# A change to a kernel

A Trainium2 kernel in raw Bass. Each change is traced through the code before it is run; then its result is given, and at the end why.

## The inputs

From the reference program:

~~~python
D_MODEL = 1024
BATCH = 1
SEQ = 512
DEPTH = 1
DEC_BATCH = 1
DEC_SEQ = 256
PAST_LEN = 128
MIX_W = D_MODEL
ATT_W = MIX_W // 2
ATT_HEADS = 4
ATT_V_DIM = ATT_W // ATT_HEADS
ATT_QK_DIM = ATT_V_DIM // 2
ROT_DIM = ATT_QK_DIM // 4
ROPE_THETA = 500000.0
Q_BLOCK = 128
M_W = MIX_W - ATT_W
M_HEADS = 4
M_HEAD_DIM = M_W // M_HEADS
M_CHUNK = 128
CONV_K = 5
N_GATES = 4 * M_HEADS
SPLITS = (ATT_W, ATT_W, ATT_W, M_W, M_W, M_W, M_W, N_GATES)
PROJ_W = sum(SPLITS)
SPLIT_AT = tuple(sum(SPLITS[:j + 1]) for j in range(len(SPLITS) - 1))
PEER_HEADS = 8
PEER_QDIM = 256
PEER_HALF = PEER_QDIM // 2
N_KEYS = 128
N_EXPERTS = N_KEYS * N_KEYS
PEER_TOPK = 16
PEER_BLOCK = 128
PLE_DIM = 256
EPS = 1e-6
kernel_name = "hymba_diffattn_mlstm_peer_encoder"
_drawn_inputs = setup_inputs
def setup_inputs(seed: int = 0) -> dict:
    key = jax.random.key(seed)
    ks = jax.random.split(key, 24)
    f32 = jnp.float32
    nrm = lambda k, shape, scale: jax.random.normal(k, shape, f32) * scale
    gain = lambda k, shape: 1.0 + 0.02 * jax.random.normal(k, shape, f32)
    f_bias = jnp.linspace(3.0, 6.0, M_HEADS, dtype=f32)
    zb = jnp.zeros((M_HEADS,), f32)
    gate_off = jnp.stack([zb, f_bias, zb, f_bias])
    gate_bias = (0.1 * jax.random.normal(ks[6], (DEPTH, 4, M_HEADS), f32) + gate_off).reshape(DEPTH, N_GATES)
    return {
        "x_prompt": nrm(ks[0], (BATCH, SEQ, D_MODEL), 1.0),
        "x_sample": nrm(ks[1], (DEC_BATCH, DEC_SEQ, D_MODEL), 1.0),
        "p_prompt": nrm(ks[2], (DEPTH, BATCH, SEQ, PLE_DIM), 1.0),
        "p_sample": nrm(ks[3], (DEPTH, DEC_BATCH, DEC_SEQ, PLE_DIM), 1.0),
        "norm_mix": gain(ks[4], (DEPTH, D_MODEL)),
        "w_in": nrm(ks[5], (DEPTH, D_MODEL, PROJ_W), D_MODEL ** -0.5),
        "gate_bias": gate_bias,
        "conv_qk": nrm(ks[7], (DEPTH, CONV_K, 2 * M_W), CONV_K ** -0.5),
        "lambda_qk": nrm(ks[8], (DEPTH, 4, ATT_QK_DIM), 0.1),
        "attn_gain": gain(ks[9], (DEPTH, ATT_V_DIM)),
        "mlstm_gain": gain(ks[10], (DEPTH, M_W)),
        "w_out": nrm(ks[11], (DEPTH, MIX_W, D_MODEL), MIX_W ** -0.5),
        "norm_ffn": gain(ks[12], (DEPTH, D_MODEL)),
        "peer_wq": nrm(ks[13], (DEPTH, D_MODEL, PEER_HEADS * PEER_QDIM), D_MODEL ** -0.5),
        "peer_subkeys": nrm(ks[14], (DEPTH, PEER_HEADS, 2, N_KEYS, PEER_HALF), PEER_HALF ** -0.5),
        "peer_u": nrm(ks[15], (DEPTH, N_EXPERTS, D_MODEL), D_MODEL ** -0.5),
        "peer_v": nrm(ks[16], (DEPTH, N_EXPERTS, D_MODEL), PEER_HEADS ** -0.5),
        "norm_ple": gain(ks[17], (DEPTH, D_MODEL)),
        "ple_w_gate": nrm(ks[18], (DEPTH, D_MODEL, D_MODEL), D_MODEL ** -0.5),
        "ple_w_proj": nrm(ks[19], (DEPTH, PLE_DIM, D_MODEL), PLE_DIM ** -0.5),
        "norm_final": gain(ks[20], (D_MODEL,)),
    }
def setup_inputs(seed=0):
    import zlib
    import numpy as np
    out = dict(_drawn_inputs(seed))
    spreads = {}
    factors = {'attn_gain': 9.719,
     'mlstm_gain': 8.529,
     'norm_ffn': 9.068,
     'norm_ple': 64.0,
     'norm_final': 8.674}
    for name, (base, spread) in spreads.items():
        noise = np.random.default_rng([zlib.crc32(name.encode()), seed]).standard_normal(out[name].shape)
        drawn = base * np.exp(spread * noise) if base else spread * noise
        out[name] = __import__('jax').numpy.asarray(drawn.astype(out[name].dtype))
    for name, factor in factors.items():
        out[name] = (out[name] * factor).astype(out[name].dtype)
    return out
~~~

## The kernel

This version passes the check below. Parts that the changes do not touch are left out, as marked.

~~~python
from contextlib import ExitStack
import concourse.bass as bass
from concourse import mybir
ALU = mybir.AluOpType
ACT = mybir.ActivationFunctionType
AX = mybir.AxisListType
F32 = mybir.dt.float32
U32 = mybir.dt.uint32
BF16 = mybir.dt.bfloat16
P = 128
D = 1024
DC = D // P
NT = 6
TOK = NT * P
SEQS = [(0, 4), (4, 2)]
H = 4
HALF = 8
QK = 64
NGATE = 16
PH = 8
K16 = 16
NSLOT = PH * K16
EPS = 1e-6
LAM_INIT = 0.2
NEG = -3.0e38
NK = 128
TU = 8
ND = NT - 1
DTOK = ND * P
HALF_T = DTOK // 2
UNITS = P // TU
RING = 4
PART = 4 * TU
NBANK = 5
GRP = 4
NGRP = NK // GRP
U_FIRST = 4
PARTS = P // PART
TILE_STEPS = PARTS + 1
GATED_ROWS, PLAIN_ROWS = 5, 4
TILE_ROWS = PARTS * GATED_ROWS + PLAIN_ROWS
LAST_STEPS = NK // 4 - U_FIRST - ND * TILE_STEPS - 1
assert ND * TILE_ROWS + LAST_STEPS * PLAIN_ROWS == NSLOT
TOPK_STEPS = 48 + 2 + 25 + 10 + 1 + 2
BLOCKS = [("mq", 1536), ("mk", 2048), ("mv", 2560), ("mo", 3072), ("aq", 0), ("ak", 512), ("av", 1024)]
GATE0 = 3584
NIN = len(BLOCKS)
def hymba_layer(nc, x_a, x_b, pT_a, pT_b, norm_mix, w_in, gate_w, gate_b, conv_w, lambda_qk, attn_gain,
                mlstm_gain, w_out, norm_ffn, peer_wq, subkeysT, uT, peer_u, peer_v, norm_ple,
                ple_w_gate, ple_w_proj, norm_final, rope, y_a, y_b):
    ctx = ExitStack()
    with ctx:
        def sb(name, shape, dt=F32):
            return ctx.enter_context(nc.sbuf_tensor(name, shape, dt))
        def sem(name):
            return ctx.enter_context(nc.semaphore(name))
        WORDS = 48640
        arena = sb("arena", [P, WORDS])
        def view(at, *dims):
            n = 1
            for d in dims:
                n *= d
            assert at + n <= WORDS, (at, dims)
            v = arena[:, at:at + n]
            if len(dims) == 2:
                return v.rearrange("p (a b) -> p a b", a=dims[0])
            if len(dims) == 3:
                return v.rearrange("p (a b c) -> p a b c", a=dims[0], b=dims[1])
            return v
        X = view(0, NT, D)
        HT_AT = NT * D
        hT = view(HT_AT, DC, TOK)
        catT = hT
        W_AT = HT_AT + DC * TOK
        W = view(W_AT, 2, DC, 512)
        FREE = W_AT + 2 * DC * 512
# ... lines 77 to 113 left out
        G_AT = R1 + 6 * D
        gst = [view(G_AT + (2 + i) * NK * PART, NK, PART) for i in range(2)]
        X_AT = G_AT + NK * P
# ... lines 117 to 119 left out
        S_AT = X_AT + DC * TOK
        now = view(S_AT, 2 * PH * P)
        cand = view(S_AT + 2048, PH, K16 * K16)
        onehot = view(S_AT + 4096, NSLOT, K16)
        hn2 = view(S_AT, 2, D)
        junk2 = view(S_AT + 2 * D, D)
        wbc2 = view(S_AT + 3 * D, D)
        O_AT = S_AT + 6144
        oh = view(O_AT, 2 * TU, 2, NK)
        gst_a = view(O_AT + 4096, 2, DTOK)
        E_AT = O_AT + 4096 + 2 * DTOK
        xn = view(E_AT, D)
        rows = [view(E_AT + D, D), view(X_AT + DC * DTOK, D)]
        u_rows = rows + [view(G_AT + (GRP + i) * D, D) for i in range(2)]
        v_rows_now = rows + [view(R1 + i * D, D) for i in range(2)]
# ... lines 135 to 196 left out
        kp = [0]
        def peer_tiny(*dims, dt=F32):
            n = 1
            for d in dims:
                n *= d
            v = pk[:, kp[0]:kp[0] + n]
            kp[0] += n
            assert kp[0] <= 2740
            if dt != F32:
                v = v.bitcast(dt)
            if len(dims) == 2:
                v = v.rearrange("p (a b) -> p a b", a=dims[0])
            elif len(dims) == 3:
                v = v.rearrange("p (a b c) -> p a b c", a=dims[0], b=dims[1])
            return v
        topv = peer_tiny(PH, 2, K16)
        topi = peer_tiny(PH, 2, K16, dt=U32)
        topf = peer_tiny(PH, 2, K16)
        bestv = peer_tiny(PH, K16)
        bestc = peer_tiny(PH, K16, dt=U32)
        rank_u = peer_tiny(NSLOT, dt=U32)
        rank = peer_tiny(NSLOT)
        e1 = peer_tiny(NSLOT)
        e2 = peer_tiny(NSLOT)
        gate = peer_tiny(NSLOT)
        eT = peer_tiny(3, P)
        iota_f = peer_tiny(NK)
        idx = peer_tiny(NSLOT, dt=U32)
        idx_now = peer_tiny(RING, dt=U32)
        gate0 = peer_tiny(NSLOT)
        dots = peer_tiny(NSLOT)
        coef = peer_tiny(NSLOT)
# ... lines 229 to 231 left out
        ps = ctx.enter_context(nc.psum_tensor("ps", [P, 8, 512], F32))
# ... lines 233 to 237 left out
        made = sem("made")
        mk = sem("mk")
        N = {k: {e: sem(f"{k}_{e}") for e in ("ssq", "var", "rstd", "hn", "trans", "hT")}
# ... lines 241 to 262 left out
        score_ready, score_out, now_ready = sem("score_ready"), [sem("score_out0"), sem("score_out1")], sem("now_ready")
        x_split = sem("x_split")
        u_ready = [sem(f"u_ready{i}") for i in range(4)]
        uh_done, u_split = sem("uh_done"), sem("u_split")
        up_done = sem("up_done")
        gelu_done = sem("gelu_done")
        ga_out = [sem("ga_out0"), sem("ga_out1")]
        chosen, tab_trans, tab_done, gate_ready = sem("chosen"), sem("tab_trans"), sem("tab_done"), sem("gate_ready")
        oh_ready = sem("oh_ready")
        g_mm, g_evac = sem("g_mm"), sem("g_evac")
        g_out = [sem("g_out0"), sem("g_out1")]
        x_done, weighed = sem("x_done"), sem("weighed")
        held = {e: sem(f"held_{e}") for e in ("dve", "pool", "act")}
        idx_ready, idx_staged = sem("idx_ready"), sem("idx_staged")
        row_ready = [sem(f"row_ready{i}") for i in range(RING)]
# ... lines 278 to 291 left out
        def seq_of(t):
            return SEQS[0] if t < 4 else SEQS[1]
        def x_rows(t):
            src = x_a if t < 4 else x_b
            r = (t - seq_of(t)[0]) * P
            return src[r:r + P, :]
        def row_of(w):
            return w.rearrange("(a n) -> a n", a=1).to_broadcast([P, D])
        scr_s = nc.dram_tensor("scr_scores", (NT, P, 2 * PH, P), F32, kind="Internal").ap()
        scr_a = nc.dram_tensor("scr_gelu", (NK, P, DTOK), F32, kind="Internal").ap()
        scr_g = nc.dram_tensor("scr_gates", (ND * PARTS, P, NK, PART), F32, kind="Internal").ap()
        v_rows = peer_v.rearrange("(a b) d -> a b d", b=NK)
        def wait_for(eng, signal, value):
            eng.wait_ge(signal, value)
            if not isinstance(value, int):
                eng.sem_inc(held[{nc.vector.engine: "dve", nc.gpsimd.engine: "pool", nc.scalar.engine: "act"}[eng.engine]], 1)
# ... lines 308 to 312 left out
        PROJ_ENDS = (8, 16, 22, 28, 34, 40, 46)
        def block_read(n):
            if n < NIN:
                return proj_done, PROJ_ENDS[n]
            if n < PQ0:
                return out_done, NT * (n - NIN + 1)
            return pq_done, 4 * (n - PQ0 + 1)
# ... lines 320 to 334 left out
        def _(sp):
            def load_block(n):
                if 2 <= n < PG0:
                    sp.wait_ge(*block_read(n - 2))
                sp.dma_start(W[:, n % 2], w_blocks[n].rearrange("(c p) n -> p c n", p=P)).then_inc(w_ready[n % 2], 16)
# ... lines 340 to 351 left out
            sp.wait_ge(N["mix"]["hn"], NT)
            sp.dma_start(lq, lambda_qk.rearrange("(o a) b -> o a b", o=1).to_broadcast([P, 4, QK])).then_inc(lam_ready, 16)
            for n in range(2, NIN + 2):
                load_block(n)
# ... lines 356 to 364 left out
            for n in range(NIN + 2, PG0):
                load_block(n)
            sp.wait_ge(ps_done, 2 * PH)
            sp.wait_ge(x_split, 2)
            with sp.Fori(0, NK // 4) as i:
# ... lines 370 to 372 left out
            def load_v(g, b):
                sp.wait_ge(vl_done, g * GRP + GRP)
                sp.dma_start(vf[:, b], v_rows[:, bass.ds(g * GRP, GRP), :]).then_inc(v_ready[b], 16)
            def load_weights(g, b):
                sp.wait_ge(act_done, g * GRP + GRP)
                sp.dma_start(af[b], scr_a[bass.ds(g * GRP, GRP)].rearrange("k p n -> p k n")).then_inc(ga_ready[b], 16)
                sp.dma_start(gf[b], scr_g[:, :, bass.ds(g * GRP, GRP)].rearrange("s p k n -> p s (k n)")).then_inc(ga_ready[b], 16)
# ... lines 380 to 386 left out
            load_weights(0, 0)
            sp.wait_ge(up_done, NK + 2)
            for b in range(2):
                sp.wait_ge(ga_out[b], 16 * NK // 2 + 16)
            load_weights(1, 1)
            with sp.Fori(1, NGRP // 2) as i:
# ... lines 393 to 412 left out
        def _(pool):
            g = nc.gpsimd
            g.memset(ident[:], 0.0).then_inc(mk, 1)
            g.iota(iota16, pattern=[[1, K16]], base=0, channel_multiplier=0,
                   allow_small_or_imprecise_dtypes=True).then_inc(mk, 1)
            g.iota(iota_f, pattern=[[1, NK]], base=0, channel_multiplier=0,
                   allow_small_or_imprecise_dtypes=True).then_inc(mk, 1)
            pool.wait_ge(mk, 3)
            g.affine_select(out=ident[:], in_=ident[:], compare_op=ALU.not_equal, fill=1.0, base=0,
                            pattern=[[-1, P]], channel_multiplier=1).then_inc(made, 1)
            g.memset(preA[:, :, 0:2], 0.0).then_inc(made, 1)
            g.memset(preA[:, :, 514:516], 0.0).then_inc(made, 1)
            g.memset(preB[:, :, 0:2], 0.0).then_inc(made, 1)
            g.memset(preB[:, :, 258:260], 0.0).then_inc(made, 1)
            g.memset(vm[:, :, :, P:P + 1], 1.0).then_inc(made, 1)
            pool.wait_ge(N["mix"]["hn"], NT)
            pool.sem_inc(row_used, RING)
            g.memset(sel, 0.0).then_inc(mk, 1)
            pool.wait_ge(mk, 4)
            for i in range(2 * H):
                row = 32 * (i // H) + i % H
                g.affine_select(out=sel[:, i], in_=sel[:, i], compare_op=ALU.not_equal, fill=-1.0,
                                base=-row, pattern=[[0, P]], channel_multiplier=1).then_inc(made, 1)
            for h in range(H):
                for j in range(NT):
                    for d in range(2):
                        pool.wait_ge(w_exp, 2 * NT * h + 2 * j + d + 1)
                        t0, n = seq_of(j)
                        o = (j - t0) * P
# ... lines 442 to 445 left out
            for q in range(2 * PH):
                pool.wait_ge(ps_copied, q + 1)
                pool.dma_start(scr_s[:, :, q].rearrange("t p n -> p t n"), sst[:, q % 2]).then_inc(score_out[q % 2], 16)
            pool.sem_inc(u_split, 4)
            pool.sem_inc(vl_done, 2 * GRP)
            def split_u(i, k):
                n = i * 4 + k
                wait_for(pool, uh_done, n + 1)
                src = uf[:, k].rearrange("p (c n) -> p c n", c=DC)
                g.tensor_tensor(ul[k % 2], src, uh[k % 2], ALU.subtract).then_inc(u_split, 1)
            def gather(table, into, r, slot, first):
                wait_for(pool, row_used, r + 1)
                g.tensor_copy(idx_now[:, slot:slot + 1], idx[:, bass.ds(r - first, 1)]).then_inc(idx_staged, 1)
                wait_for(pool, idx_staged, r + 1)
                g.indirect_dma_start(out=into[slot], out_offset=None, in_=table,
                                     in_offset=bass.IndirectOffsetOnAxis(ap=idx_now[:, slot:slot + 1], axis=0),
                                     ).then_inc(row_ready[slot], 16)
            with pool.Fori(0, U_FIRST) as i:
                for k in range(4):
                    split_u(i, k)
            pool.wait_ge(idx_ready, 1)
            def step(i, row, first_slot, n_rows):
                for k in range(4):
                    split_u(i, k)
                    for j in range(k * n_rows // 4, (k + 1) * n_rows // 4):
                        gather(peer_u, u_rows, row + j, (first_slot + j) % RING, 0)
# ... lines 472 to 480 left out
            def split_v(n, b, k):
                wait_for(pool, vh_done, n + 1)
                g.tensor_tensor(vbf[:, b, 1, k], vf[:, b, k], vbf[:, b, 0, k], ALU.subtract).then_inc(vl_done, 1)
            for k in range(GRP):
                split_v(k, 0, k)
            pool.wait_ge(up_done, NK + 2)
            for k in range(RING):
                gather(peer_v, v_rows_now, NSLOT + k, k, NSLOT)
# ... lines 489 to 497 left out
        def _(pe):
            def norm_transposes(k):
                for t in range(NT):
                    pe.wait_ge(N[k]["hn"], t + 1)
                    for half in range(2):
                        n = 2 * t + half
                        if n >= 2:
                            pe.wait_ge(N[k]["hT"], n - 1)
                        src = (hn if k == "mix" else hn2)[:, t % 2]
                        for c in range(4):
                            mm = nc.tensor.transpose(ps[:, half, c * P:(c + 1) * P],
                                                     src[:, (4 * half + c) * P:(4 * half + c + 1) * P], ident[:])
                        mm.then_inc(N[k]["trans"], 1)
            def contract(out, lhs, rhs, n=DC):
                for c in range(n):
                    mm = nc.tensor.matmul(out, lhs(c), rhs(c), start=(c == 0), stop=(c == n - 1))
                return mm
# ... lines 515 to 523 left out
            def bank_free(g):
                if g < 4:
                    pe.wait_ge(gates_copied, 4)
                else:
                    pe.wait_ge(proj_copied, g - 3)
            def qk_transposes(u):
                pe.wait_ge(rope_done, u + 1)
                if u >= 1:
                    pe.wait_ge(qk_copied, u)
                for c in range(4):
                    mm = nc.tensor.transpose(ps[:, 5, c * P:(c + 1) * P], stg[:, u % 2, c * P:(c + 1) * P], ident[:])
                mm.then_inc(qk_trans, 1)
# ... lines 536 to 561 left out
            def broadcast(h):
                if h >= 1:
                    pe.wait_ge(w_exp, 2 * NT * h)
                for d in range(2):
                    nc.tensor.matmul(ps[:, 2 * d, :], sel[:, d * H + h], gates["M"][:, 0:512], start=True, stop=True)
                    mm = nc.tensor.matmul(ps[:, 1, 256 * d:256 * d + 256], sel[:, d * H + h], gates["M"][:, 512:TOK],
                                          start=True, stop=True)
                mm.then_inc(bc_done, 1)
            def products(h, j):
                n = NT * h + j
                t0, nt = seq_of(j)
                if n == 0:
                    pe.wait_ge(silu_done, 2 * H)
                else:
                    pe.wait_ge(ws_ready, n)
                nc.tensor.matmul(ps[:, 3, 0:nt * P], mT[:, H + h, j * P:(j + 1) * P],
                                 mT[:, h, t0 * P:(t0 + nt) * P], start=True, stop=True).then_inc(s_done, 1)
# ... lines 579 to 619 left out
            def scores_of(m):
                h, t = divmod(m, NT)
                t0, nt = seq_of(t)
                if m >= 2:
                    pe.wait_ge(prob_exp, 2 * (m - 1))
                for c in range(2):
                    mm = nc.tensor.matmul(ps[:, 2 * (m % 2) + c, 0:nt * P], aT[QK * c:QK * c + QK, h, t * P:(t + 1) * P],
                                          aT[QK * c:QK * c + QK, H + h, t0 * P:(t0 + nt) * P], start=True, stop=True)
                mm.then_inc(sc_done, 1)
            def turn(m):
                nt = seq_of(m % NT)[1]
                pe.wait_ge(comb_done, m + 1)
                if m >= 2:
                    pe.wait_ge(combT_done, m - 1)
                for c in range(nt):
                    mm = nc.tensor.transpose(ps[:, 4 + m % 2, c * P:(c + 1) * P], comb[:, m % 2, c * P:(c + 1) * P], ident[:])
                mm.then_inc(ctr_done, 1)
            def values(m):
                h, t = divmod(m, NT)
                t0, nt = seq_of(t)
                pe.wait_ge(combT_done, m + 1)
                if m >= 2:
                    pe.wait_ge(att_done, m - 1)
                contract(ps[:, 6 + m % 2, 0:P], lambda c: combT[:, m % 2, c * P:(c + 1) * P],
                         lambda c: av[:, t0 + c, h * P:(h + 1) * P], nt).then_inc(att_mm, 1)
# ... lines 645 to 648 left out
            MU = NT * H
# ... lines 650 to 690 left out
                def score(q):
                    pe.wait_ge(pq_copied, q + 1)
                    if q >= 1:
                        pe.wait_ge(ps_copied, q)
                    for t in range(NT):
                        mm = nc.tensor.matmul(ps[:, 6 + t // 4, (t % 4) * P:(t % 4 + 1) * P], qT[:, q % 2, t * P:(t + 1) * P],
                                              subk[:, q, :], start=True, stop=True)
                    mm.then_inc(ps_done, 1)
# ... lines 699 to 703 left out
            def up(n, k):
                pe.wait_ge(u_split, n + 5)
                pe.wait_ge(gelu_done, n + 1)
                for c in range(DC):
                    for w, x in ((uh, xh), (uh, xl), (ul, xh)):
                        for b in range(2):
                            mm = nc.tensor.matmul(ps[:, 2 * (k % 2) + b, 0:HALF_T], w[k % 2][:, c, :],
                                                  x[:, c, b * HALF_T:(b + 1) * HALF_T],
                                                  start=(c == 0 and w is uh and x is xh),
                                                  stop=(c == DC - 1 and w is ul))
                mm.then_inc(up_done, 1)
            def gate_matrices(n, k):
                pe.wait_ge(oh_ready, n + 1)
                pe.wait_ge(g_evac, n + 1)
                for i in range(TU):
                    s = TU * (k % 2) + i
                    mm = nc.tensor.matmul(ps[:, 4 + 2 * (k % 2) + i // 4, (i % 4) * P:(i % 4 + 1) * P],
                                          oh[:, s, 0], oh[:, s, 1], start=True, stop=True)
                mm.then_inc(g_mm, 1)
            def turn_tables(t):
                pe.wait_ge(gate_ready, t + 2)
                pe.wait_ge(g_evac, t * 16 + 2)
                for i, e in enumerate((e1, e2, gate)):
                    mm = nc.tensor.transpose(ps[:, 4, i * P:(i + 1) * P], e, ident[:])
                mm.then_inc(tab_trans, 1)
# ... lines 729 to 740 left out
            with pe.Fori(U_FIRST + ND * TILE_STEPS, NK // 4) as i:
                for k in range(4):
                    up(i * 4 + k, k)
            pe.wait_ge(gelu_done, NK + 2)
            pe.wait_ge(g_evac, ND * UNITS + 2)
            pe.sem_inc(dn_done, 4 * ND)
# ... lines 747 to 775 left out
        def _(act):
            a = nc.scalar
            def norm(k):
                for t in range(NT):
                    if k == "mix":
                        act.wait_ge(x_ready[t], 16)
                    j = junk if k == "mix" else junk2
                    if t >= 1:
                        act.wait_ge(N[k]["ssq"], t)
                    a.activation(j, X[:, t], ACT.Square, accum_out=ssq[:, t:t + 1]).then_inc(N[k]["ssq"], 1)
                act.wait_ge(N[k]["var"], 1)
                a.activation(rstd, var, ACT.Sqrt).then_inc(N[k]["rstd"], 1)
            def norm_copies(k):
                for n in range(2 * NT):
                    t, half = divmod(n, 2)
                    act.wait_ge(N[k]["trans"], n + 1)
                    a.activation(hT[:, 4 * half:4 * half + 4, t * P:(t + 1) * P],
                                 ps[:, half, :].rearrange("p (c n) -> p c n", c=4), ACT.Copy).then_inc(N[k]["hT"], 1)
            norm("mix")
            norm_copies("mix")
            def qk_copy(u):
                act.wait_ge(qk_trans, u + 1)
                t, part = u % NT, u // NT
                a.activation(aT[:, H * part:H * part + H, t * P:(t + 1) * P],
                             ps[:, 5, :].rearrange("p (c n) -> p c n", c=4), ACT.Copy).then_inc(qk_copied, 1)
# ... lines 801 to 864 left out
            MU = NT * H
            def exps(m):
                nt = seq_of(m % NT)[1]
                act.wait_ge(nm_done, m + 1)
                if m >= 2:
                    act.wait_ge(comb_done, m - 1)
                else:
                    act.wait_ge(num_done, MU)
                for c in range(2):
                    a.activation(prob[:, m % 2, c, 0:nt * P], ps[:, 2 * (m % 2) + c, 0:nt * P], ACT.Exp,
                                 bias=nmax[:, m % 2, c:c + 1], scale=QK ** -0.5,
                                 accum_out=z[:, m % 2, c:c + 1]).then_inc(prob_exp, 1)
            def copy_turned(m):
                nt = seq_of(m % NT)[1]
                act.wait_ge(ctr_done, m + 1)
                if m >= 2:
                    act.wait_ge(att_mm, m - 1)
                a.activation(combT[:, m % 2, 0:nt * P], ps[:, 4 + m % 2, 0:nt * P], ACT.Copy).then_inc(combT_done, 1)
            def take_att(m):
                h, t = divmod(m, NT)
                act.wait_ge(att_mm, m + 1)
                a.activation(att[:, t, h * P:(h + 1) * P], ps[:, 6 + m % 2, 0:P], ACT.Copy)
                if m >= 1:
                    act.wait_ge(att_done, m)
                a.activation(junk_sq, ps[:, 6 + m % 2, 0:P], ACT.Square,
                             accum_out=ass_[:, t * H + h:t * H + h + 1]).then_inc(att_done, 1)
# ... lines 891 to 900 left out
            for t in range(NT):
# ... lines 902 to 905 left out
                for h in range(H):
                    ins = a.activation(catT[:, H + h, t * P:(t + 1) * P], ps[:, 1, h * P:(h + 1) * P], ACT.Copy,
                                       scale=mgain[:, h:h + 1])
                ins.then_inc(cat_done, 1)
            act.wait_ge(out_added, 2 * NT)
            norm("ffn")
# ... lines 912 to 923 left out
            def evacuate(n, k, p):
                wait_for(act, g_mm, n + 3)
                for b in range(2):
                    ins = a.activation(gst[p % 2][:, :, TU * k + 4 * b:TU * k + 4 * b + 4].rearrange("p k t -> p t k"),
                                       ps[:, 4 + 2 * (k % 2) + b, :].rearrange("p (t k) -> p t k", t=4), ACT.Copy)
                ins.then_inc(g_evac, 1)
            def first_part_of_u(steps, k):
                wait_for(act, u_ready[k], steps * 16 + 16)
                a.activation(uh[k % 2], uf[:, k].rearrange("p (c n) -> p c n", c=DC), ACT.Copy).then_inc(uh_done, 1)
            def gelu(step, k, cast=True):
                n, pairs = step * 4 + k, step * 2 + k // 2
                wait_for(act, ga_out[k % 2], pairs * 16 + 16)
                wait_for(act, up_done, n + 3)
                a.activation(gst_a[:, k % 2].rearrange("p (b n) -> p b n", b=2),
                             ps[:, 2 * (k % 2):2 * (k % 2) + 2, 0:HALF_T], ACT.Gelu).then_inc(gelu_done, 1)
                if cast:
                    first_part_of_u(step if k < 2 else step + 1, (k + 2) % 4)
                wait_for(act, gelu_done, n + 3)
                act.dma_start(scr_a[bass.ds(n, 1)].rearrange("o p n -> (o p) n"), gst_a[:, k % 2]).then_inc(ga_out[k % 2], 16)
            def gate_exps(t):
                wait_for(act, best_ready, t + 1)
                a.activation(gate, bestv.rearrange("p a b -> p (a b)"), ACT.Exp).then_inc(gate_e, 1)
            def load_scores(t):
                wait_for(act, chosen, t)
                act.dma_start(now, scr_s[bass.ds(t, 1)].rearrange("o p q n -> (o p) (q n)")).then_inc(now_ready, 16)
            for q in range(2):
                act.wait_ge(score_out[q], 16 * PH)
            act.wait_ge(x_split, 2)
            act.dma_start(now, scr_s[0].rearrange("p q n -> p (q n)")).then_inc(now_ready, 16)
            for k in range(2):
                first_part_of_u(0, k)
            for part in range(2):
                with act.Fori(part * U_FIRST // 2, (part + 1) * U_FIRST // 2) as i:
                    for k in range(4):
                        gelu(i, k)
                gate_exps(part)
                if part == 0:
                    load_scores(1)
            def tile_gelus(t, more):
                for p in range(PARTS):
                    wait_for(act, g_out[p % 2], t * (16 * PARTS // 2) + 16 * (p // 2 + 1))
                    for k in range(4):
                        gelu(t * TILE_STEPS + (p + U_FIRST), k)
                        evacuate(t * UNITS + (4 * p + k), k, p)
                    if more and p == PARTS - 2:
                        gate_exps(t + 2)
                    wait_for(act, g_evac, t * UNITS + (4 * p + 6))
                    act.dma_start(scr_g[bass.ds(t * PARTS + p, 1)].rearrange("o p k n -> (o p) k n"), gst[p % 2],
                                  ).then_inc(g_out[p % 2], 16)
            def plain_gelus(t):
                for k in range(4):
                    gelu(t * TILE_STEPS + (U_FIRST + PARTS), k)
            load_scores(2)
            with act.Fori(0, ND - 2) as t:
                tile_gelus(t, True)
                load_scores(t + 3)
                plain_gelus(t)
            tile_gelus(ND - 2, True)
            plain_gelus(ND - 2)
            tile_gelus(ND - 1, False)
            plain_gelus(ND - 1)
            def first_part_of_v(i, b):
                wait_for(act, v_ready[b], i * 16 + 16)
                for k in range(GRP):
                    a.activation(vbf[:, b, 0, k], vf[:, b, k], ACT.Copy).then_inc(vh_done, 1)
# ... lines 989 to 1014 left out
        def _(dve):
            v = nc.vector
            steps = [0]
            def link(ins):
                steps[0] += 1
                ins.then_inc(dve_step, 1)
                dve.wait_ge(dve_step, steps[0])
            def norm(k, gain, loads):
# ... lines 1023 to 1027 left out
                for t in range(NT):
# ... lines 1029 to 1033 left out
                    v.scalar_tensor_tensor((hn if k == "mix" else hn2)[:, t % 2], X[:, t], rstd[:, t:t + 1], gain,
                                           ALU.mult, ALU.mult).then_inc(y_ready if k == "fin" else N[k]["hn"], 1)
            norm("mix", wbc, 1)
            dve.wait_ge(consts_ready, 16 * 6)
# ... lines 1038 to 1052 left out
            def convolve(c):
                dve.wait_ge(proj_copied, 2 * (c + 1))
                for k in range(5):
                    for src, dst, n in ((preA, mT[:, c, 0:512], 512), (preB, mT[:, c, 512:TOK], 256)):
                        w = convw[:, c, k:k + 1]
                        if k == 0:
                            ins = v.tensor_scalar(dst, src[:, c, 0:n], w, None, ALU.mult)
                        else:
                            ins = v.scalar_tensor_tensor(dst, src[:, c, k:k + n], w, dst, ALU.mult, ALU.add)
                    if k < 4:
                        link(ins)
                ins.then_inc(conv_done, 1)
# ... lines 1065 to 1069 left out
            def scan(dst, src, op):
                for t0, nt in SEQS:
                    cols = slice(t0 * P, (t0 + nt) * P)
                    v.tensor_tensor_scan(dst[0:32, cols], src[0:32, cols], src[0:32, cols], 0.0, op, ALU.bypass)
                    ins = v.tensor_tensor_scan(dst[32:36, cols][:, ::-1], src[32:36, cols][:, ::-1],
                                               src[32:36, cols][:, ::-1], 0.0, op, ALU.bypass)
                link(ins)
# ... lines 1077 to 1099 left out
            KSCALE = float(P) ** -0.5
            def mlstm_weights(h, j):
                n = NT * h + j
                t0, nt = seq_of(j)
                i = j - t0
                dve.wait_ge(s_done, n + 1)
                dve.wait_ge(w_mask, 2 * n + 2)
                for d in range(2):
                    lo, hi = (i * P, nt * P) if d == 0 else (0, (i + 1) * P)
                    w = (wsA if nt == 4 else wsB)[:, d, i, lo:hi]
                    ins = v.scalar_tensor_tensor(w, ps[:, 3, lo:hi], KSCALE, w, ALU.mult, ALU.mult)
                ins.then_inc(ws_ready, 1)
# ... lines 1112 to 1136 left out
            MU = NT * H
            def maxima(m):
                nt = seq_of(m % NT)[1]
                dve.wait_ge(sc_done, m + 1)
                b = 2 * (m % 2)
                link(v.tensor_reduce(nmax[:, m % 2], ps[:, b:b + 2, 0:nt * P], AX.X, ALU.max, negate=True))
                v.tensor_scalar(nmax[:, m % 2], nmax[:, m % 2], QK ** -0.5, None, ALU.mult).then_inc(nm_done, 1)
            def combine(m):
                nt = seq_of(m % NT)[1]
# ... lines 1146 to 1182 left out
            for q in range(2 * PH):
# ... lines 1184 to 1188 left out
                if q == 1:
                    dve.wait_ge(N["ffn"]["hT"], 2 * NT)
                    v.tensor_copy(xh, hT[:, :, P:TOK]).then_inc(x_split, 1)
                    dve.wait_ge(x_split, 1)
                    v.tensor_tensor(xl, hT[:, :, P:TOK], xh, ALU.subtract).then_inc(x_split, 1)
                    v.scalar_tensor_tensor(xn, X[:, 0], rstd[:, 0:1], wbc2, ALU.mult, ALU.mult).then_inc(xn_done, 1)
            dve.wait_ge(mk, 3)
            def choose(t):
                k = [0]
                def tlink(ins):
                    k[0] += 1
                    ins.then_inc(topk_step, 1)
                    wait_for(dve, topk_step, t * TOPK_STEPS + k[0])
                def top16(vals, inds, src):
                    tlink(v.max(vals[:, 0:8], src))
                    v.max_index(inds[:, 0:8], vals[:, 0:8], src)
                    tlink(v.match_replace(src, vals[:, 0:8], src, NEG))
                    tlink(v.max(vals[:, 8:16], src))
                    return v.max_index(inds[:, 8:16], vals[:, 8:16], src)
                wait_for(dve, now_ready, t * 16 + 16)
                for h in range(PH):
                    for half in range(2):
                        last = top16(topv[:, h, half], topi[:, h, half], now[:, (2 * h + half) * P:(2 * h + half + 1) * P])
                        yield
                last.then_inc(chosen, 1)
                wait_for(dve, chosen, t + 1)
                tlink(v.tensor_copy(topf, topi))
                tlink(v.tensor_tensor(cand.rearrange("p h (i j) -> p h i j", i=K16),
                                      topv[:, :, 0].unsqueeze(3).to_broadcast([P, PH, K16, K16]),
                                      topv[:, :, 1].unsqueeze(2).to_broadcast([P, PH, K16, K16]), ALU.add))
                for h in range(PH):
                    last = top16(bestv[:, h], bestc[:, h], cand[:, h])
                    yield
                tlink(last)
                for shift, half, e in ((True, 0, e1), (False, 1, e2)):
                    c = bestc.rearrange("p a b -> p (a b)")
                    if shift:
                        tlink(v.tensor_scalar(rank_u, c, 4, None, ALU.logical_shift_right))
                    else:
                        tlink(v.tensor_scalar(rank_u, c, 15, None, ALU.bitwise_and))
                    tlink(v.tensor_copy(rank, rank_u))
                    yield
                    tlink(v.tensor_tensor(onehot, rank.unsqueeze(2).to_broadcast([P, NSLOT, K16]),
                                          iota16.unsqueeze(1).to_broadcast([P, NSLOT, K16]), ALU.is_equal))
                    yield
                    oh4 = onehot.rearrange("p (h j) r -> p h j r", h=PH)
                    tlink(v.tensor_tensor(oh4, oh4, topf[:, :, half].unsqueeze(2).to_broadcast([P, PH, K16, K16]), ALU.mult))
                    yield
                    tlink(v.tensor_reduce(e, onehot, AX.X, ALU.add))
                    yield
                if isinstance(t, int) and t == 0:
                    link(v.scalar_tensor_tensor(rank, e1, float(NK), e2, ALU.mult, ALU.add))
                    v.tensor_copy(idx, rank).then_inc(idx_ready, 1)
                tlink(v.tensor_copy(gsum, bestv[:, :, 0]))
                v.tensor_tensor(bestv, bestv, gsum.unsqueeze(2).to_broadcast([P, PH, K16]), ALU.subtract).then_inc(best_ready, 1)
                yield "exp"
                wait_for(dve, gate_e, t + 1)
                g3 = gate.rearrange("p (h n) -> p h n", h=PH)
                tlink(v.tensor_reduce(gsum, g3, AX.X, ALU.add))
                tlink(v.reciprocal(gsum, gsum))
                (v.tensor_tensor(g3, g3, gsum.unsqueeze(2).to_broadcast([P, PH, K16]), ALU.mult)).then_inc(gate_ready, 1)
                assert k[0] == TOPK_STEPS, k[0]
            def tables(t):
                wait_for(dve, tab_trans, t + 1)
                v.tensor_copy(eT.rearrange("p a n -> p (a n)"), ps[:, 4, 0:3 * P]).then_inc(tab_done, 1)
                wait_for(dve, tab_done, t + 1)
            def dot(rounds, slot, col):
                wait_for(dve, row_ready[slot], rounds * 16 + 16)
                x = u_rows[slot]
                v.tensor_tensor_reduce(x, x, xn, 1.0, 0.0, ALU.mult, ALU.add, dots_now[:, col:col + 1]).then_inc(row_used, 1)
            def keep_dots(at, n, used, turn):
                wait_for(dve, row_used, used)
                v.tensor_copy(dots[:, bass.ds(at, n)], dots_now[:, 0:n]).then_inc(dots_copied, 1)
                wait_for(dve, dots_copied, turn + 1)
            def plain_dots(row, rounds, turn):
                for j in range(PLAIN_ROWS):
                    dot(rounds + j // RING, j % RING, j)
                keep_dots(row, PLAIN_ROWS, row + (PLAIN_ROWS + RING), turn)
            def build(n, j):
                wait_for(dve, g_mm, n + 1)
                for i in range(TU):
                    col, s = TU * j + i, TU * (j % 2) + i
                    v.tensor_scalar(oh[:, s, 0], iota_f, eT[:, 0, col:col + 1], None, ALU.is_equal)
                    ins = v.tensor_scalar(oh[:, s, 1], iota_f, eT[:, 1, col:col + 1], eT[:, 2, col:col + 1],
                                          ALU.is_equal, ALU.mult)
                ins.then_inc(oh_ready, 1)
            def tile_gates(t, following):
                tables(t)
                steps = following
                at_exp, left = False, 4
                for j in range(P // TU):
                    build(t * 16 + j, j)
                    while steps is not None and j >= 1 and (at_exp is False or j == 13):
                        stop = next(steps, "end")
                        left -= 1
                        at_exp = at_exp or stop == "exp"
                        if stop == "end" or (j < 12 and left == 0) or (at_exp and j < 13):
                            break
                    left = 4
                    for r in range(j * GATED_ROWS // 4, (j + 1) * GATED_ROWS // 4):
                        dot(t * (TILE_ROWS // RING) + r // RING, r % RING, r)
                n = PARTS * GATED_ROWS
                keep_dots(t * TILE_ROWS, n, t * TILE_ROWS + (n + RING), t * 2)
                plain_dots(t * TILE_ROWS + n, t * (TILE_ROWS // RING) + n // RING, t * 2 + 1)
            dve.wait_ge(xn_done, 1)
            for _ in choose(0):
                pass
            dve.wait_ge(gate_ready, 1)
            link(v.tensor_copy(gate0, gate))
            for _ in choose(1):
                pass
            with dve.Fori(0, ND - 1) as t:
                tile_gates(t, choose(t + 2))
            tile_gates(ND - 1, None)
            with dve.Fori(0, LAST_STEPS) as i:
                plain_dots(i * PLAIN_ROWS + ND * TILE_ROWS, i + ND * TILE_ROWS // RING, i + 2 * ND)
            v.memset(rz, 0.0).then_inc(dots_done, 1)
            v.sem_inc(act_done, 2 * GRP)
            v.sem_inc(add_done, 2 * ND)
            def weigh(n, b, k, i):
                if k == 0:
                    wait_for(dve, ga_ready[b], i * 32 + 32)
                x = af[b][:, k]
                x3 = x.rearrange("p (s n) -> p s n", s=ND * PARTS)
                v.tensor_tensor(x3, x3, gf[b][:, :, k * PART:(k + 1) * PART], ALU.mult).then_inc(weighed, 1)
                dve.wait_ge(weighed, n * 2 + 1)
                v.tensor_copy(abf[:, b, 0, k], x).then_inc(weighed, 1)
                dve.wait_ge(weighed, n * 2 + 2)
                v.tensor_tensor(abf[:, b, 1, k], x, abf[:, b, 0, k], ALU.subtract).then_inc(act_done, 1)
            def add_banks(n0, outs):
                for o in outs:
                    t, half = divmod(o, 2)
                    dve.wait_ge(dn_done, n0 + (o + 1 + 4 * ND))
                    dve.wait_ge(add_done, n0 + (o + 1))
                    x = X[:, t + 1, half * 512:half * 512 + 512]
                    v.tensor_tensor(x, ps[:, o % NBANK, :], x, ALU.add).then_inc(add_done, 1)
            def add_row(rounds, n, k):
                wait_for(dve, row_ready[k], rounds * 16 + 16)
                wait_for(dve, row_used, n + (NSLOT + RING))
                v.scalar_tensor_tensor(X[:, 0], v_rows_now[k], coef[:, bass.ds(n, 1)], X[:, 0],
                                       ALU.mult, ALU.add).then_inc(row_used, 1)
            OUTS = ((0, 1, 2), (3, 4, 5), (6, 7), (8, 9))
            def group(i, b, more):
                for k in range(GRP):
                    if more:
# ... lines 1334 to 1347 left out
            dve.wait_ge(coef_done, 1)
            dve.wait_ge(gelu_done, NK + 2)
            for b in range(2):
                dve.wait_ge(ga_out[b], 16 * NK // 2 + 16)
            with dve.Fori(0, NGRP // 2 - 1) as i:
                group(i, 0, True)
# ... lines 1354 to 1356 left out
            dve.wait_ge(add_done, NGRP * 2 * ND + 2 * ND)
            dve.wait_ge(row_used, 2 * NSLOT + RING)
            v.memset(rz, 0.0).then_inc(x_done, 1)
            norm("ple", wbc2, 3)
# ... lines 1361 to 1370 left out
def kernel(**inputs):
# ... lines 1372 to 1374 left out
    def arr(name):
        return np.ascontiguousarray(inputs[name])
# ... lines 1377 to 1385 left out
    half = np.arange(0, 2 * HALF, 2, dtype=np.float32) / np.float32(2 * HALF)
# ... lines 1387 to 1406 left out
    args = [nc.dram_tensor(k, a.shape, mybir.dt.from_np(a.dtype), kind="ExternalInput").ap() for k, a in arrays.items()]
    args += [nc.dram_tensor(k, (n, D), F32, kind="ExternalOutput").ap() for k, n in (("y_a", 4 * P), ("y_b", 2 * P))]
# ... lines 1409 to 1412 left out
~~~

## The check

Each version is built for the chip and then run in the instruction-level simulator with its race detector on. The run must end, and the outputs must be finite and agree with the reference within bounds. A version can fail by a data race, a semaphore race, a deadlock, NaN or inf, wrong values, a read of memory that it has not written, or a refusal by the build. The simulator fills memory that was never written with NaN and refuses most reads of bytes that still belong to an earlier tile.

## Change 1, to the kernel above

~~~diff
--- before.py
+++ after.py
@@ -41,7 +41,8 @@
 TILE_ROWS = PARTS * GATED_ROWS + PLAIN_ROWS
 LAST_STEPS = NK // 4 - U_FIRST - ND * TILE_STEPS - 1
 assert ND * TILE_ROWS + LAST_STEPS * PLAIN_ROWS == NSLOT
-TOPK_STEPS = 48 + 2 + 25 + 10 + 1 + 2
+KEY_STEPS = 48
+TOPK_STEPS = KEY_STEPS + 2 + 25 + 10 + 1 + 2
 BLOCKS = [("mq", 1536), ("mk", 2048), ("mv", 2560), ("mo", 3072), ("aq", 0), ("ak", 512), ("av", 1024)]
 GATE0 = 3584
 NIN = len(BLOCKS)
@@ -125,7 +126,7 @@
         junk2 = view(S_AT + 2 * D, D)
         wbc2 = view(S_AT + 3 * D, D)
         O_AT = S_AT + 6144
-        oh = view(O_AT, 2 * TU, 2, NK)
+        oh = arena[:, O_AT:O_AT + 4 * TU * NK].bitcast(BF16).rearrange("p (s a t n) -> p s a t n", s=2, a=4, t=TU)
         gst_a = view(O_AT + 4096, 2, DTOK)
         E_AT = O_AT + 4096 + 2 * DTOK
         xn = view(E_AT, D)
@@ -219,7 +220,9 @@
         e1 = peer_tiny(NSLOT)
         e2 = peer_tiny(NSLOT)
         gate = peer_tiny(NSLOT)
-        eT = peer_tiny(3, P)
+        eT = peer_tiny(P).bitcast(BF16).rearrange("p (a n) -> p a n", a=2)
+        iota_keys = peer_tiny(NK // 2).bitcast(BF16)
+        gT = peer_tiny(P).bitcast(BF16).rearrange("p (a n) -> p a n", a=2)
         iota_f = peer_tiny(NK)
         idx = peer_tiny(NSLOT, dt=U32)
         idx_now = peer_tiny(RING, dt=U32)
@@ -268,7 +271,7 @@
         gelu_done = sem("gelu_done")
         ga_out = [sem("ga_out0"), sem("ga_out1")]
         chosen, tab_trans, tab_done, gate_ready = sem("chosen"), sem("tab_trans"), sem("tab_done"), sem("gate_ready")
-        oh_ready = sem("oh_ready")
+        oh_step, oh_ready = sem("oh_step"), sem("oh_ready")
         g_mm, g_evac = sem("g_mm"), sem("g_evac")
         g_out = [sem("g_out0"), sem("g_out1")]
         x_done, weighed = sem("x_done"), sem("weighed")
@@ -418,6 +421,7 @@
             g.iota(iota_f, pattern=[[1, NK]], base=0, channel_multiplier=0,
                    allow_small_or_imprecise_dtypes=True).then_inc(mk, 1)
             pool.wait_ge(mk, 3)
+            g.tensor_copy(iota_keys, iota_f).then_inc(mk, 1)
             g.affine_select(out=ident[:], in_=ident[:], compare_op=ALU.not_equal, fill=1.0, base=0,
                             pattern=[[-1, P]], channel_multiplier=1).then_inc(made, 1)
             g.memset(preA[:, :, 0:2], 0.0).then_inc(made, 1)
@@ -428,7 +432,7 @@
             pool.wait_ge(N["mix"]["hn"], NT)
             pool.sem_inc(row_used, RING)
             g.memset(sel, 0.0).then_inc(mk, 1)
-            pool.wait_ge(mk, 4)
+            pool.wait_ge(mk, 5)
             for i in range(2 * H):
                 row = 32 * (i // H) + i % H
                 g.affine_select(out=sel[:, i], in_=sel[:, i], compare_op=ALU.not_equal, fill=-1.0,
@@ -713,12 +717,13 @@
                                                   stop=(c == DC - 1 and w is ul))
                 mm.then_inc(up_done, 1)
             def gate_matrices(n, k):
-                pe.wait_ge(oh_ready, n + 1)
+                pe.wait_ge(oh_ready, n * 3 + 3)
                 pe.wait_ge(g_evac, n + 1)
                 for i in range(TU):
-                    s = TU * (k % 2) + i
-                    mm = nc.tensor.matmul(ps[:, 4 + 2 * (k % 2) + i // 4, (i % 4) * P:(i % 4 + 1) * P],
-                                          oh[:, s, 0], oh[:, s, 1], start=True, stop=True)
+                    for part in range(2):
+                        mm = nc.tensor.matmul(ps[:, 4 + 2 * (k % 2) + i // 4, (i % 4) * P:(i % 4 + 1) * P],
+                                              oh[:, k % 2, 0, i], oh[:, k % 2, 2 + part, i],
+                                              start=(part == 0), stop=(part == 1))
                 mm.then_inc(g_mm, 1)
             def turn_tables(t):
                 pe.wait_ge(gate_ready, t + 2)
@@ -959,8 +964,10 @@
                 gate_exps(part)
                 if part == 0:
                     load_scores(1)
-            def tile_gelus(t, more):
+            def tile_gelus(t, more, load=False):
                 for p in range(PARTS):
+                    if load and p == 1:
+                        load_scores(t + 3)
                     wait_for(act, g_out[p % 2], t * (16 * PARTS // 2) + 16 * (p // 2 + 1))
                     for k in range(4):
                         gelu(t * TILE_STEPS + (p + U_FIRST), k)
@@ -974,9 +981,11 @@
                 for k in range(4):
                     gelu(t * TILE_STEPS + (U_FIRST + PARTS), k)
             load_scores(2)
-            with act.Fori(0, ND - 2) as t:
-                tile_gelus(t, True)
-                load_scores(t + 3)
+            tile_gelus(0, True)
+            load_scores(3)
+            plain_gelus(0)
+            with act.Fori(1, ND - 2) as t:
+                tile_gelus(t, True, load=True)
                 plain_gelus(t)
             tile_gelus(ND - 2, True)
             plain_gelus(ND - 2)
@@ -1192,9 +1201,16 @@
                     dve.wait_ge(x_split, 1)
                     v.tensor_tensor(xl, hT[:, :, P:TOK], xh, ALU.subtract).then_inc(x_split, 1)
                     v.scalar_tensor_tensor(xn, X[:, 0], rstd[:, 0:1], wbc2, ALU.mult, ALU.mult).then_inc(xn_done, 1)
-            dve.wait_ge(mk, 3)
+            dve.wait_ge(mk, 4)
+            def best_keys(t):
+                return choice(t, True)
+            def best_experts(t):
+                return choice(t, False)
             def choose(t):
-                k = [0]
+                yield from best_keys(t)
+                yield from best_experts(t)
+            def choice(t, keys):
+                k = [0 if keys else KEY_STEPS]
                 def tlink(ins):
                     k[0] += 1
                     ins.then_inc(topk_step, 1)
@@ -1205,12 +1221,16 @@
                     tlink(v.match_replace(src, vals[:, 0:8], src, NEG))
                     tlink(v.max(vals[:, 8:16], src))
                     return v.max_index(inds[:, 8:16], vals[:, 8:16], src)
-                wait_for(dve, now_ready, t * 16 + 16)
-                for h in range(PH):
-                    for half in range(2):
-                        last = top16(topv[:, h, half], topi[:, h, half], now[:, (2 * h + half) * P:(2 * h + half + 1) * P])
-                        yield
-                last.then_inc(chosen, 1)
+                if keys:
+                    wait_for(dve, now_ready, t * 16 + 16)
+                    for h in range(PH):
+                        for half in range(2):
+                            last = top16(topv[:, h, half], topi[:, h, half], now[:, (2 * h + half) * P:(2 * h + half + 1) * P])
+                            if h == PH - 1 and half == 1:
+                                last.then_inc(chosen, 1)
+                            yield
+                    assert k[0] == KEY_STEPS, k[0]
+                    return
                 wait_for(dve, chosen, t + 1)
                 tlink(v.tensor_copy(topf, topi))
                 tlink(v.tensor_tensor(cand.rearrange("p h (i j) -> p h i j", i=K16),
@@ -1250,8 +1270,11 @@
                 assert k[0] == TOPK_STEPS, k[0]
             def tables(t):
                 wait_for(dve, tab_trans, t + 1)
-                v.tensor_copy(eT.rearrange("p a n -> p (a n)"), ps[:, 4, 0:3 * P]).then_inc(tab_done, 1)
-                wait_for(dve, tab_done, t + 1)
+                v.tensor_copy(gT[:, 0], ps[:, 4, 2 * P:3 * P]).then_inc(tab_done, 1)
+                v.tensor_copy(eT, ps[:, 4, 0:2 * P].rearrange("p (a n) -> p a n", a=2)).then_inc(tab_done, 1)
+                wait_for(dve, tab_done, t * 3 + 2)
+                v.tensor_tensor(gT[:, 1], ps[:, 4, 2 * P:3 * P], gT[:, 0], ALU.subtract).then_inc(tab_done, 1)
+                wait_for(dve, tab_done, t * 3 + 3)
             def dot(rounds, slot, col):
                 wait_for(dve, row_ready[slot], rounds * 16 + 16)
                 x = u_rows[slot]
@@ -1260,19 +1283,24 @@
                 wait_for(dve, row_used, used)
                 v.tensor_copy(dots[:, bass.ds(at, n)], dots_now[:, 0:n]).then_inc(dots_copied, 1)
                 wait_for(dve, dots_copied, turn + 1)
-            def plain_dots(row, rounds, turn):
+            def plain_dots(row, rounds, turn, between=iter(())):
                 for j in range(PLAIN_ROWS):
                     dot(rounds + j // RING, j % RING, j)
+                    for _ in range(4):
+                        next(between, None)
                 keep_dots(row, PLAIN_ROWS, row + (PLAIN_ROWS + RING), turn)
             def build(n, j):
                 wait_for(dve, g_mm, n + 1)
-                for i in range(TU):
-                    col, s = TU * j + i, TU * (j % 2) + i
-                    v.tensor_scalar(oh[:, s, 0], iota_f, eT[:, 0, col:col + 1], None, ALU.is_equal)
-                    ins = v.tensor_scalar(oh[:, s, 1], iota_f, eT[:, 1, col:col + 1], eT[:, 2, col:col + 1],
-                                          ALU.is_equal, ALU.mult)
-                ins.then_inc(oh_ready, 1)
-            def tile_gates(t, following):
+                units = oh[:, j % 2]
+                every_key = iota_keys.unsqueeze(1).to_broadcast([P, TU, NK])
+                def over_keys(table):
+                    return table[:, TU * j:TU * j + TU].unsqueeze(2).to_broadcast([P, TU, NK])
+                v.tensor_tensor(units[:, 1], every_key, over_keys(eT[:, 1]), ALU.is_equal).then_inc(oh_step, 1)
+                v.tensor_tensor(units[:, 0], every_key, over_keys(eT[:, 0]), ALU.is_equal).then_inc(oh_ready, 1)
+                wait_for(dve, oh_step, n + 1)
+                for part in range(2):
+                    v.tensor_tensor(units[:, 2 + part], units[:, 1], over_keys(gT[:, part]), ALU.mult).then_inc(oh_ready, 1)
+            def tile_gates(t, following, in_plain=iter(())):
                 tables(t)
                 steps = following
                 at_exp, left = False, 4
@@ -1289,7 +1317,9 @@
                         dot(t * (TILE_ROWS // RING) + r // RING, r % RING, r)
                 n = PARTS * GATED_ROWS
                 keep_dots(t * TILE_ROWS, n, t * TILE_ROWS + (n + RING), t * 2)
-                plain_dots(t * TILE_ROWS + n, t * (TILE_ROWS // RING) + n // RING, t * 2 + 1)
+                plain_dots(t * TILE_ROWS + n, t * (TILE_ROWS // RING) + n // RING, t * 2 + 1, in_plain)
+                for _ in in_plain:
+                    pass
             dve.wait_ge(xn_done, 1)
             for _ in choose(0):
                 pass
@@ -1297,8 +1327,10 @@
             link(v.tensor_copy(gate0, gate))
             for _ in choose(1):
                 pass
-            with dve.Fori(0, ND - 1) as t:
-                tile_gates(t, choose(t + 2))
+            tile_gates(0, choose(2), best_keys(3))
+            with dve.Fori(1, ND - 2) as t:
+                tile_gates(t, best_experts(t + 2), best_keys(t + 3))
+            tile_gates(ND - 2, best_experts(ND))
             tile_gates(ND - 1, None)
             with dve.Fori(0, LAST_STEPS) as i:
                 plain_dots(i * PLAIN_ROWS + ND * TILE_ROWS, i + ND * TILE_ROWS // RING, i + 2 * ND)
~~~

### Trace

1. Hunks in order:
- `KEY_STEPS = 48`; `TOPK_STEPS` stays 88.
- `oh` becomes bf16 `[P,2,4,8,128]`.
- `eT`, `gT`, `iota_keys` become bf16 in `pk`.
- New semaphore `oh_step`.
- Pool copies `iota_f` into `iota_keys` (+1 on `mk`).
- Pool's `mk` wait goes 4→5.
- `gate_matrices` waits `oh_ready` 3n+3; two matmuls per output, banks 4–7.
- `tile_gelus` may call `load_scores` at p=1.
- ACT peels tile 0.
- DVE's `mk` wait goes 3→4; `choose` splits into keys and experts.
- `chosen` moves inside the loop.
- `tables`: three writes, `tab_done` 3 per tile.
- `plain_dots` takes `between`; `build` uses four `tensor_tensor`.
- `tile_gates` drains `in_plain`.
- DVE peels tiles 0 and 3.

2. Space. `4*TU*NK` = 4096 words = 8192 bf16 = 2·4·8·128, and `gst_a` starts at `O_AT + 4096`. In `pk`, 384 words become 128+64+128 = 320, below the old total under the 2740 assert.

3. `mk`. Pool: three increments, `wait_ge(mk, 3)`, copy →4, `memset(sel)` →5. The copy reads `iota_f` after that wait. `wait_ge(mk, 5)` needs both later increments before `affine_select` on `sel`. Can DVE's `wait_ge(mk, 4)` be met by the memset with the copy unfinished? The Trainium skill, "GPSIMD Engine Reference", warns that consecutive Pool instructions are no barrier between cores; it also states that a core starts the next instruction once its share of the current one is finished, and that completion needs all eight cores. A completed memset thus implies a completed copy, so value 4 belongs to the copy. A second chain covers the data: the first `build` follows `now_ready` 16, whose load follows `act.wait_ge(score_out[q], 16 * PH)`, and Pool issues those DMAs after its wait for 5.

4. `tables(t)`. Increments 3t+1 and 3t+2 come from the two copies; `wait_for(dve, tab_done, t * 3 + 2)` precedes the read of `gT[:, 0]`; 3t+3 precedes every `build`. Values: t=0 → 2, 3; t=4 → 14, 15. The subtract has one PSUM input and writes bf16 to SBUF, not PSUM. Are `eT` and `gT` overwritten under tile t−1's readers? `turn_tables(t)` waits `g_evac` 16t+2. The +2 start value is read from `evacuate`'s `g_mm, n + 3` and the final `ND * UNITS + 2`. So unit 16t−1 is evacuated, its matmuls waited `oh_ready` 48t, and `tab_trans` carries that to DVE. Bank 4 is next written by `gate_matrices(16t)`, behind `oh_ready` 48t+3 and so behind `tab_done` 3t+3. PE's loop (lines 729–740) is left out; no other waiter on `tab_done` is printed.

5. `build(n, j)`. `units[:, 1]` is written with +1 on `oh_step`, and `wait_for(dve, oh_step, n + 1)` precedes both multiplies. `oh_ready` gains 3 per build: n=0 → 3, n=40 → 123, n=79 → 240. Can build n+1 fill build n's count? The Trainium skill, "PSUM — Partial Sum Buffer", gives the VectorE queue as strict FIFO and completion-attached increments, and build n+1's multiplies sit behind its own `oh_step` wait, leaving one increment on the same in-order queue. Slot reuse: `g_mm, n + 1` means matmuls of unit n−2 are done; those waited 3(n−2)+3, which includes the multiplies that read `units[:, 1]`. All operands start at partition 0, and bf16 offsets `TU * j` are element-aligned.

6. Matmuls. Both operands are bf16 `[128,128]`, output fp32. Part 0 has `start=True` and clears the bank's bits; part 1 follows at once on the same 128 columns and adds. The next `start` clears bits only, after the previous group has ended. Indices 0..127 are exact in bf16, and hi+lo keeps about 16 bits of each gate; a one-hot times a bf16 value is exact.

7. `topk_step`. Keys: 16·3 = 48 links. Experts start at 48 and add 2+25+10+1+2 = 40, reaching 88. Issue order is keys0, experts0, keys1, experts1, keys2, experts2, keys3 (plain part of tile 0), experts3, keys4, experts4, keys5, experts5, so `t * TOPK_STEPS + k[0]` stays cumulative up to 528. Does each experts pass end before the next keys? `best_experts` has 8+8 yields, then "exp": j=1..4 take 16, j=5 reaches "exp", j=13 runs to "end". `choose(2)` has 33 yields, "exp" at j=9. Keys run only in `plain_dots`, after j=15: 4 rows × 4 = 16 yields, and `for _ in in_plain` reaches the assert.

8. Overwrites. `topv` and `topi` are read by two `tlink`ed instructions of experts(t+2) long before keys(t+3) writes them. `topf` is copied behind `wait_for(dve, chosen, t + 1)`, incremented by the last `max_index`. `e1`, `e2` and `best_ready` come at j≥1, after `tables(t)` waited `tab_trans`, so ACT's write of `gate` follows the transposes. `now` (S_AT..+2047) is disjoint from `cand` and `onehot`.

9. Score loads.
- load 2: `chosen` 2, before tile 0; keys2 waits 48.
- load 3: `chosen` 3, given at j=4 of tile 0; keys3 waits 64.
- load 4: t=1, p=1, `chosen` 4; keys4 waits 80.
- load 5: t=2, p=1, `chosen` 5; keys5 waits 96.

The largest index is 5 < NT. Each load waits on the increment of the keys pass that consumed the previous one, so one DMA is in flight on `now_ready`.

10. Is there a cycle at tile 0? DVE does the dot of row 20, then waits `now_ready` 64. ACT reaches `load_scores(3)` after `tile_gelus(0, True)`, which needs builds 0..15 and `best_ready` 3, both earlier on DVE. It needs `up` through n=31; by the printed `step`, `split_u(7, 3)` follows the gather of row 17, needing `row_used` 18, that is 14 dots, also earlier. Row 20 follows `split_u(8, 0)`, whose cast is in `gelu(7, 2)`, inside `tile_gelus`. Row 22 needs the cast in `plain_gelus(0)`, which follows the load directly. The caller of `step` is left out; row numbers come from `GATED_ROWS` and `PLAIN_ROWS`.

11. Tiles 1 and 2. ACT reaches p=1 only after evacuating units 16t..16t+3, whose builds come after keys(t+2) on DVE, so `chosen` t+3 already holds. `gate_exps(t + 2)` at p=2 needs "exp" (j=5); DVE waits `gate_e` at j=13, and ACT's preceding evacuations need builds up to 11 only. Tile 3 pairs experts5 with `gate_exps(5)`; tile 4 has neither.

12. Weighing. No count, slot or bound disagrees, and no wait lacks its increment. The riskiest new access is DVE's read of Pool-written `iota_keys` behind `dve.wait_ge(mk, 4)`, closed by per-core order and by `pool.wait_ge(mk, 5)` ahead of the `score_out` chain. Next is the reuse of `now`, closed by `wait_for(act, chosen, t)`. The version is expected to pass.

Verdict before the run: it passes the check (chance of passing: 77 in 100).

### Result

The version passed the check.

## Why change 1 passed

A near version failed with a data race:

~~~text
RaceCondition: Single-core race (core 0)
READ(arena) without proper synchronization with prior op WRITE(arena) which is Pool instruction #16, but this READ is only synchronized with Pool instructions through #10.
Prior Instruction I-257 :  PL Memset out=[dt.float32@arena_set+4096:[[48640, 36], [1, 1024]]] mode=Const constant=0  update:S[mk]++1
Current Instruction I-259 :  PL TensorScalarAffineSelect out=[dt.float32@arena_set+4096:[[48640, 36], [1, 128]]] in=[R[Pool_val_-1082130432_260], dt.float32@arena_set+4096:[[48640, 36], [1, 128]]] base=0 pattern=[[0, 128]] channel_multiplier=1 compare_op=AluOpType.not_equal fill_value=nan  update:S[made]++1
~~~

From that version to this one:

~~~diff
--- before.py
+++ after.py
@@ -433,5 +433,5 @@
             pool.sem_inc(row_used, RING)
             g.memset(sel, 0.0).then_inc(mk, 1)
-            pool.wait_ge(mk, 4)
+            pool.wait_ge(mk, 5)
             for i in range(2 * H):
                 row = 32 * (i // H) + i % H
@@ -965,6 +965,8 @@
                 if part == 0:
                     load_scores(1)
-            def tile_gelus(t, more):
+            def tile_gelus(t, more, load=False):
                 for p in range(PARTS):
+                    if load and p == 1:
+                        load_scores(t + 3)
                     wait_for(act, g_out[p % 2], t * (16 * PARTS // 2) + 16 * (p // 2 + 1))
                     for k in range(4):
@@ -980,7 +982,9 @@
                     gelu(t * TILE_STEPS + (U_FIRST + PARTS), k)
             load_scores(2)
-            with act.Fori(0, ND - 2) as t:
-                tile_gelus(t, True)
-                load_scores(t + 3)
+            tile_gelus(0, True)
+            load_scores(3)
+            plain_gelus(0)
+            with act.Fori(1, ND - 2) as t:
+                tile_gelus(t, True, load=True)
                 plain_gelus(t)
             tile_gelus(ND - 2, True)
~~~

The fragile place is the count on `mk`. The change adds `g.tensor_copy(iota_keys, iota_f).then_inc(mk, 1)`, so Pool now raises `mk` five times: `memset(ident)`, two `iota`, the copy, then `g.memset(sel, 0.0)`. Before the change the memset was the fourth increment and `pool.wait_ge(mk, 4)` covered it. Now only `pool.wait_ge(mk, 5)` needs both the copy and the memset.

The near version kept `pool.wait_ge(mk, 4)`, which the copy alone meets. Its message shows the result: I-259, an `affine_select` on 36 partitions × 128 words at `arena_set+4096`, reads what the memset I-257 wrote (36 × 1024, the 2·H slices of `sel`). The read is synchronized only through Pool instruction #10, while the write is #16.

The deciding rule comes from the message: a Pool read of an earlier Pool write needs Pool to be synchronized through the writer, by a wait that covers it or an explicit drain; here `pool.wait_ge(mk, 5)` is that wait, since it reaches the memset's own increment. The Trainium skill, "GPSIMD Engine Reference", states that consecutive Pool instructions are no barrier between cores, and names stale reads where a different core wrote. Both instructions here cover the same partitions, so harm on a chip is not run and unclear.

DVE's new read of `iota_keys` sits behind `dve.wait_ge(mk, 4)`, and also behind `now_ready`, whose first load ACT issues after waiting on `score_out`; Pool issues the `score_out` DMAs after its wait for 5. The simulator pass settles nothing about the chip.

The trace in hindsight. The forecast was right, and step 3 decided it: it counted `mk` to 4 at the copy and 5 at `memset(sel)`, and named `wait_ge(mk, 5)` as the guard of `affine_select` on `sel`. The near version's race is that pair.

One sentence of step 7 is false as written: "Keys run only in `plain_dots`" holds for keys 3 to 5 only. Keys 0 and 1 run before tile 0, and keys 2 runs inside `choose(2)` at j=1..4 of tile 0, as step 9 counts. The order and the counts of step 7 stand.

The result settles, for the simulator, that `dve.wait_ge(mk, 4)` raises no semaphore race, that the bf16 operands build, and that the reordered loads do not deadlock. Step 4 inferred the start value 2 of `g_evac`, and step 5 that of `g_mm`, from printed waits. Steps 4 and 10 rested on left-out lines: PE's tile loop and the caller of `step`. Step 12 ranked the `iota_keys` read riskiest, while the near run failed on `sel`.

To carry over. When a change adds an increment to an existing semaphore, recount every later wait on it, same-engine waits included, and check that each value still reaches the increment of the instruction it was meant to cover.
